# A change to a kernel

A Trainium2 kernel in Tile. Each change is traced through the code before it is run; then its result is given, and at the end why.

## The inputs

From the reference program:

~~~python
D_MODEL = 1024
BATCH = 1
SEQ = 512
DEPTH = 1
CHUNK = 64
M_HEADS = 4
M_HEAD_DIM = 256
M_WIDTH = M_HEADS * M_HEAD_DIM
SB_HEADS = 8
SB_HEAD_DIM = 128
SB_WIDTH = SB_HEADS * SB_HEAD_DIM
CONV_WIDTH = 4
Q_BLOCK = 128
N_BRANCH = 2
EPS = 1e-6
SPLIT_SIZES = (M_WIDTH, M_WIDTH, M_WIDTH,
               M_HEADS, M_HEADS,
               M_WIDTH, M_WIDTH,
               SB_WIDTH, SB_WIDTH, SB_WIDTH,
               SB_WIDTH,
               N_BRANCH * D_MODEL)
IN_COLS = 5 * M_WIDTH + 2 * M_HEADS + 4 * SB_WIDTH + N_BRANCH * D_MODEL
kernel_name = "hybrid_mlstm_stickbreaking_gated_merge"
_drawn_inputs = setup_inputs
def setup_inputs(seed: int = 0) -> dict:
    key = jax.random.key(seed)
    ks = jax.random.split(key, 13)
    f32 = jnp.float32
    x = jax.random.normal(ks[0], (BATCH, SEQ, D_MODEL), f32)
    norm_w = 1.0 + 0.02 * jax.random.normal(ks[1], (D_MODEL,), f32)
    w_in = jax.random.normal(ks[2], (D_MODEL, IN_COLS), f32) * D_MODEL ** -0.5
    b_in = 0.02 * jax.random.normal(ks[3], (IN_COLS,), f32)
    f_start = 3 * M_WIDTH + M_HEADS
    b_in = b_in.at[f_start:f_start + M_HEADS].add(jnp.linspace(3.0, 6.0, M_HEADS, dtype=f32))
    conv_w = jax.random.normal(ks[4], (CONV_WIDTH, 2 * M_WIDTH), f32) * CONV_WIDTH ** -0.5
    conv_b = 0.02 * jax.random.normal(ks[5], (2 * M_WIDTH,), f32)
    mlstm_norm_w = 1.0 + 0.02 * jax.random.normal(ks[6], (M_WIDTH,), f32)
    sb_q_norm_w = 1.0 + 0.02 * jax.random.normal(ks[7], (SB_HEAD_DIM,), f32)
    sb_k_norm_w = 1.0 + 0.02 * jax.random.normal(ks[8], (SB_HEAD_DIM,), f32)
    w_proj_m = jax.random.normal(ks[9], (M_WIDTH, D_MODEL), f32) * M_WIDTH ** -0.5
    w_proj_s = jax.random.normal(ks[10], (SB_WIDTH, D_MODEL), f32) * SB_WIDTH ** -0.5
    w_out = jax.random.normal(ks[11], (D_MODEL, D_MODEL), f32) * D_MODEL ** -0.5
    return {"x": x, "norm_w": norm_w, "w_in": w_in, "b_in": b_in,
            "conv_w": conv_w, "conv_b": conv_b, "mlstm_norm_w": mlstm_norm_w,
            "sb_q_norm_w": sb_q_norm_w, "sb_k_norm_w": sb_k_norm_w,
            "w_proj_m": w_proj_m, "w_proj_s": w_proj_s, "w_out": w_out}
def setup_inputs(seed=0):
    import zlib
    import numpy as np
    out = dict(_drawn_inputs(seed))
    spreads = {}
    factors = {'norm_w': 5.746,
     'conv_b': 8.0,
     'mlstm_norm_w': 8.0,
     'sb_q_norm_w': 8.0,
     'sb_k_norm_w': 8.0}
    for name, (base, spread) in spreads.items():
        noise = np.random.default_rng([zlib.crc32(name.encode()), seed]).standard_normal(out[name].shape)
        drawn = base * np.exp(spread * noise) if base else spread * noise
        out[name] = __import__('jax').numpy.asarray(drawn.astype(out[name].dtype))
    for name, factor in factors.items():
        out[name] = (out[name] * factor).astype(out[name].dtype)
    return out
~~~

## The kernel

This version passes the check below. Parts that the changes do not touch are left out, as marked.

~~~python
from contextlib import ExitStack
import concourse.bass as bass
import concourse.tile as tile
from concourse import mybir
from concourse._compat import with_exitstack
from concourse.masks import make_identity
F32 = mybir.dt.float32
FR = mybir.dt.float32r
BF = mybir.dt.bfloat16
AF = mybir.ActivationFunctionType
OP = mybir.AluOpType
D = 1024
T = 512
KT = 8
TB = 4
NQK = 18
EPS = 1e-6
C_MQ, C_MK, C_MV, C_MI, C_MF, C_MO, C_MZ = 0, 1024, 2048, 3072, 3076, 3080, 4104
C_SQ, C_SK, C_SV, C_SZ, C_GM, C_GS = 5128, 6152, 7176, 8200, 9224, 10248
SB_START = [10, 13, 16, 19, 31, 33, 36, 39]
M_START = [52, 56, 70, 76]
GATES_PREP, GATES_START = 3, 4
TURNED = {("q", 0), ("q", 1), ("k", 1)}
REST = {11, 16, 20, 23, 24, 32, 44, 64}
AHEAD, LOADS = 2, 4
@with_exitstack
def tile_hybrid_layer(
    ctx: ExitStack,
    tc: tile.TileContext,
    x: bass.AP,
    norm_w: bass.AP,
    w_in: bass.AP,
    b_in: bass.AP,
    conv_w: bass.AP,
    conv_b: bass.AP,
    mlstm_norm_w: bass.AP,
    sb_q_norm_w: bass.AP,
    sb_k_norm_w: bass.AP,
    w_proj_m: bass.AP,
    w_proj_s: bass.AP,
    w_out: bass.AP,
    out: bass.AP,
):
    nc = tc.nc
    xf = x.flatten_outer_dims()
    of = out.flatten_outer_dims()
    def pool(name, bufs=1, **k):
        return ctx.enter_context(tc.tile_pool(name=name, bufs=bufs, **k))
    cst = pool("cst")
    hp = pool("hp")
    sp = pool("sp")
    mp = pool("mp")
    tiny = pool("tiny", 4)
    psd = pool("psd", 4, space=bass.MemoryType.PSUM)
    psa = pool("psa", 4, space=bass.MemoryType.PSUM)
    ctx.enter_context(tc.manual_schedule())
    BUFS = {"stg": 3, "wh": 3, "wl": 3, "tmp": 2, "acc": 1, "om": 3, "P5": 2, "A": 4,
            "qk": 9, "vh": 5, "vl": 5, "y": 16, "brow": 1}
    MISC = {"om", "tmp", "acc", "brow", "stg"}
    def blk(tag, dt=F32, shape=(512,), name=None, p=128):
        where = mp if tag in MISC else sp
        return where.tile([p] + list(shape), dt, name=name or tag, tag=tag, bufs=BUFS[tag])
    def two(tag, dt=F32, name=None):
        t = blk(tag, dt, (2, 512), name=name)
        return t[:, 0, :], t[:, 1, :]
    def dense_ps():
        return psd.tile([128, 512], F32, name="dps", tag="dps")
    def att_ps():
        return psa.tile([128, 512], F32, name="aps", tag="aps")
    def mm3(ps, ah, al, bh, bl, first, last):
        nc.tensor.matmul(ps, ah, bh, start=first, stop=False)
        nc.tensor.matmul(ps, ah, bl, start=False, stop=False)
        nc.tensor.matmul(ps, al, bh, start=False, stop=last)
    def split(src, hi, lo):
        nc.scalar.activation(hi, src, AF.Copy)
        nc.vector.tensor_tensor(lo, src, hi.bitcast(F32), op=OP.subtract)
    class Unit:
        def __init__(self, src, c0, rows=None):
            if rows is None:
                self.ap = src[:, c0:c0 + 128].rearrange("(k p) c -> p k c", p=128)
                self.shape = [KT, 128]
            else:
                self.ap = src[rows:rows + 256, c0:c0 + 512].rearrange("(k p) c -> p k c", p=128)
                self.shape = [2, 512]
            self.slow = None
            self.heavy = False
            self.by_dma = False
        def load(self, tag="stg"):
            self.st = blk(tag, shape=self.shape)
            nc.sync.dma_start(self.st, self.ap)
        def split(self):
            self.wh = blk("wh", FR, self.shape)
            self.wl = blk("wl", FR, self.shape)
            if self.by_dma:
                nc.scalar.activation(self.wh, self.st, AF.Copy)
                nc.scalar.activation(self.wl, self.st, AF.Copy, scale=-1.0)
                nc.gpsimd.dma_start(out=self.wl, in_=self.st, accum_op=OP.add)
            else:
                split(self.st, self.wh, self.wl)
    units = []
    def chan_group(src, c0, n, mov, evac, slow=None):
        for ct in range(n // 128):
            u = Unit(src, c0 + 128 * ct)
            def mm(half, u=u, ct=ct):
                if half == 0:
                    u.ps = dense_ps()
                for k in range(4 * half, 4 * half + 4):
                    mh, ml = mov(k)
                    mm3(u.ps, u.wh[:, k, :], u.wl[:, k, :], mh, ml, k == 0, k == KT - 1)
            u.mm = mm
            u.evac = lambda u=u, ct=ct: evac(ct, u.ps)
            u.slow = slow
            units.append(u)
    def tok_group(src, c0, sta, evac, first=False, b0=None, row=None):
        ps = [None] * TB
        n0 = len(units)
        def evacs(ps):
            rest = None
            for tb in range(TB):
                then = evac(tb, ps[tb])
                if rest:
                    rest()
                rest = then
            if rest:
                rest()
        if row is not None:
            later.setdefault(n0 + (0 if first else 2), []).append(lambda: row.append(bias_row(b0)))
        if first:
            for tb in range(TB):
                u = Unit(src, c0, 256 * tb)
                u.evac = lambda tb=tb: evac(tb, f_ps[tb])
                units.append(u)
            return
        for g in range(4):
            u = Unit(src, c0, 256 * g)
            def mm(half, u=u, g=g):
                for tb in (2 * half, 2 * half + 1):
                    if g == 0:
                        ps[tb] = dense_ps()
                    for i in range(2):
                        k = 2 * g + i
                        sh, sl = sta(k, tb)
                        mm3(ps[tb], sh, sl, u.wh[:, i, :], u.wl[:, i, :], k == 0, k == KT - 1)
            u.mm = mm
            u.heavy = g == 3
            u.evac = (lambda: evacs(ps)) if g == 3 else (lambda: None)
            units.append(u)
    def h_mov(k):
        return hh[:, k, :], hl[:, k, :]
    def h_sta(k, tb):
        ts = slice(tb * 128, (tb + 1) * 128)
        return hh[:, k, ts], hl[:, k, ts]
    later = {}
    now = [0]
    def defer(n, fn):
        later.setdefault(now[0] + n, []).append(fn)
    x_t = []
    def load_x(tb):
        xt = sp.tile([128, D], F32, name="x", tag="A", bufs=4)
        n = D // 2 if tb == 0 else D
        for c in range(0, D, n):
            nc.sync.dma_start(xt[:, c:c + n], xf[tb * 128:(tb + 1) * 128, c:c + n])
        x_t.append(xt)
    load_x(0)
    v_rows = blk("y", shape=(128,), p=98, name="v_rows")
    b_rows = blk("y", shape=(128,), p=56, name="b_rows")
    def rows(dst, lo, src, n):
        nc.sync.dma_start(dst[lo:lo + n, :], src.rearrange("(r p) -> r p", p=128))
    rows(v_rows, 0, norm_w, 8)
    ident = cst.tile([128, 128], F32, name="ident")
    make_identity(nc, ident)
    mhalf = cst.tile([128, 8], F32, name="mhalf")
    nc.gpsimd.memset(mhalf, -0.5)
    vec = cst.tile([128, 98], F32, name="vec")
    bvec = cst.tile([128, 56], F32, name="bvec")
    qkw = cst.tile([128, 1], F32, name="qkw")
    gbias = cst.tile([36, 1], F32, name="gbias")
    nw_t = cst.tile([128, 8], F32, name="nw_t")
    def norm_vec():
        vp = att_ps()
        nc.tensor.transpose(vp[:, 0:8], v_rows[0:8, :], ident[0:8, 0:8])
        nc.vector.tensor_copy(nw_t, vp[:, 0:8])
    def load_vecs():
        for j in range(4):
            rows(v_rows, 8 + 16 * j, conv_w[j], 16)
        rows(v_rows, 72, conv_b, 16)
        rows(v_rows, 88, mlstm_norm_w, 8)
        rows(v_rows, 96, sb_q_norm_w, 1)
        rows(v_rows, 97, sb_k_norm_w, 1)
        rows(b_rows, 0, b_in[0:2048], 16)
        rows(b_rows, 16, b_in[C_MO:C_MO + 2048], 16)
        rows(b_rows, 32, b_in[C_SZ:C_SZ + 3072], 24)
        nc.gpsimd.memset(gbias, 0.0)
        nc.sync.dma_start(gbias[0:4, :], b_in[C_MI:C_MI + 4].rearrange("(p o) -> p o", o=1))
        nc.sync.dma_start(gbias[32:36, :], b_in[C_MF:C_MF + 4].rearrange("(p o) -> p o", o=1))
    def turn_vecs():
        vp = att_ps()
        nc.tensor.transpose(vp[:, 0:98], v_rows, ident[0:98, 0:98])
        nc.tensor.transpose(vp[:, 98:154], b_rows, ident[0:56, 0:56])
        nc.vector.tensor_copy(vec, vp[:, 0:98])
        nc.vector.tensor_copy(bvec, vp[:, 98:154])
        nc.vector.scalar_tensor_tensor(qkw, vec[:, 96:97], 128 ** -0.5, vec[:, 97:98],
                                       op0=OP.mult, op1=OP.mult)
    def cw(j, ct):
        return vec[:, 8 + 16 * j + ct:9 + 16 * j + ct]
    def cb(ct):
        return vec[:, 72 + ct:73 + ct]
    def mnw(ct):
        return vec[:, 88 + ct:89 + ct]
    def bias(ct):
        return bvec[:, ct:ct + 1]
    hh = hp.tile([128, KT, T], FR, name="hh", tag="hh")
    hl = hp.tile([128, KT, T], FR, name="hl", tag="hl")
    def rstd(dst, ssq, n, eps):
        nc.gpsimd.tensor_scalar(dst, ssq, 1.0 / n, eps, op0=OP.mult, op1=OP.add)
        nc.gpsimd.tensor_tensor(dst, dst, mhalf[:, 0:dst.shape[1]], op=OP.pow)
    def x_scale(tb):
        xs = tiny.tile([128, 4], F32, name="xs", bufs=2)
        ssq, r = xs[:, 0:2], xs[:, 2:3]
        xn = x_t[tb]
        junk = blk("om", BF, (D,), name="junk")
        if tb == 0:
            for i in range(2):
                c = slice(i * D // 2, (i + 1) * D // 2)
                nc.scalar.activation(junk[:, c], xn[:, c], AF.Square, accum_out=ssq[:, i:i + 1])
            nc.gpsimd.tensor_tensor(ssq[:, 0:1], ssq[:, 0:1], ssq[:, 1:2], op=OP.add)
        else:
            nc.scalar.activation(junk, xn, AF.Square, accum_out=ssq[:, 0:1])
        rstd(r, ssq[:, 0:1], D, EPS)
        nc.vector.tensor_scalar(xn, xn, r, None, op0=OP.mult)
    def x_turn(tb):
        ts = slice(tb * 128, (tb + 1) * 128)
        xn = x_t[tb]
        for g in range(2):
            ks = slice(4 * g, 4 * g + 4)
            tp = att_ps()
            for j in range(4):
                kt = g * 4 + j
                nc.tensor.transpose(tp[:, j * 128:(j + 1) * 128], xn[:, kt * 128:(kt + 1) * 128], ident)
            dh = hh[:, ks, ts]
            nc.vector.tensor_tensor(dh, tp.rearrange("p (k t) -> p k t", k=4),
                                    nw_t[:, ks].unsqueeze(2).to_broadcast([128, 4, 128]), op=OP.mult)
            for j in range(4):
                k = 4 * g + j
                nc.vector.scalar_tensor_tensor(hl[:, k, ts], tp[:, j * 128:(j + 1) * 128], nw_t[:, k:k + 1],
                                               hh[:, k, ts].bitcast(F32), op0=OP.mult, op1=OP.subtract)
    def bias_row(c0):
        b = blk("brow")
        nc.sync.dma_start(b, bass.AP(tensor=b_in.tensor, offset=b_in.offset + c0, ap=[[0, 128], [1, 512]]))
        return b
    y_s = [None] * 8
    y_m = [None] * 8
    done = set()
    class SbSet:
        def __init__(self, s):
            self.s = s
            self.raw = {"q": [], "k": []}
            self.r = []
            self.v = []
            self.tz = {"q": [], "k": []}
        def z_group(self):
            def evac(ct, ps):
                sg = blk("tmp")
                b = bias(32 + 4 * self.s + ct)
                nc.scalar.activation(sg, ps, AF.Sigmoid, bias=b)
                t = blk("y", name="ys")
                nc.vector.scalar_tensor_tensor(t, ps, b, sg, op0=OP.add, op1=OP.mult)
                y_s[4 * self.s + ct] = t
            chan_group(w_in, C_SZ + 512 * self.s, 512, h_mov, evac)
        def qk_group(self, name, c0):
            row = []
            half = []
            def evac(tb, ps):
                if tb % 2 == 0:
                    half.extend(two("qk", name=name + "raw"))
                t = half[tb]
                nc.vector.tensor_tensor(t, ps, row[0], op=OP.add)
                self.raw[name].append(t)
                def norm():
                    ssq = tiny.tile([128, 4], F32, name="ssq", bufs=2)
                    rr = tiny.tile([128, 8], F32, name="r" + name, bufs=8 if name == "q" else 4)
                    r = rr[:, 0:4]
                    junk = blk("acc", BF, (128,), name="sqj")
                    for h in range(4):
                        nc.scalar.activation(junk, t[:, h * 128:(h + 1) * 128], AF.Square,
                                             accum_out=ssq[:, h:h + 1])
                    rstd(r, ssq, 128, EPS)
                    if name == "q":
                        rn = rr[:, 4:8]
                        nc.gpsimd.tensor_scalar(rn, r, -1.0, None, op0=OP.mult)
                        self.r.append((r, rn))
                        if (name, self.s) in TURNED and tb == TB - 1:
                            defer(1, lambda: self.turn(name, 0))
                    else:
                        def scale():
                            for h in range(4):
                                hs = slice(h * 128, (h + 1) * 128)
                                nc.vector.tensor_scalar(t[:, hs], t[:, hs], r[:, h:h + 1], None, op0=OP.mult)
                            if tb == TB - 1:
                                if (name, self.s) in TURNED:
                                    self.turn(name, 0)
                                else:
                                    done.add(("k", self.s))
                        defer(1, scale)
                if tb < 2 or name == "q" and self.s == 0:
                    norm()
                else:
                    defer(1, norm)
            tok_group(w_in, c0 + 512 * self.s, h_sta, evac, name == "q" and self.s == 0, c0 + 512 * self.s, row)
        def turn(self, name, g):
            ty = sp.tile([128, 8, TB, 32], F32, name="ty", tag="A", bufs=4)
            for tb in range(TB):
                nc.vector.transpose(ty[:, :, tb, :],
                                    self.raw[name][tb][:, 256 * g:256 * g + 256].rearrange("p (x j) -> p x j", j=32))
            def move():
                tz = blk("qk", F32, (2, 4, 128), name="tz")
                self.tz[name].append(tz)
                src = ty.rearrange("p (h b) i j -> p b h (i j)", h=2)
                for b in range(4):
                    for a in range(4):
                        q = nc.gpsimd if self.s and a % 2 else nc.sync
                        q.dma_start(tz[32 * b:32 * b + 32, :, a, :], src[32 * a:32 * a + 32, b])
            defer(1, move)
            if g == 0:
                defer(1 if name == "k" else 2, lambda: self.turn(name, 1))
            elif name == "k":
                defer(3, lambda: done.add(("k", self.s)))
        def v_group(self):
            row = []
            def evac(tb, ps):
                t = blk("tmp")
                nc.vector.tensor_tensor(t, ps, row[0], op=OP.add)
                vh = blk("vh", FR, (576,))[:, 0:512]
                vl = blk("vl", FR)
                nc.scalar.activation(vh, t, AF.Copy)
                self.v.append((vh, vl))
                if tb == TB - 1:
                    done.add(("v", self.s))
                return lambda: nc.vector.tensor_tensor(vl, t, vh.bitcast(F32), op=OP.subtract)
            tok_group(w_in, C_SV + 512 * self.s, h_sta, evac, False, C_SV + 512 * self.s, row)
        def head(self, h):
            hs = slice(h * 128, (h + 1) * 128)
            tr = []
            for name in ("q", "k"):
                th, tl = own = two("qk", FR, name=name + "tt")
                if (name, self.s) in TURNED:
                    tp = self.tz[name][h // 2][:, h % 2].rearrange("p a (i j) -> p i a j", j=32)
                    th, tl = [x.rearrange("p (i a j) -> p i a j", a=4, j=32) for x in own]
                    if name == "q" and h % 2 == 0:
                        z = self.tz[name][h // 2]
                        nc.vector.tensor_scalar(z, z, qkw, None, op0=OP.mult)
                else:
                    tp = att_ps()
                    for tb in range(TB):
                        nc.tensor.transpose(tp[:, tb * 128:(tb + 1) * 128], self.raw[name][tb][:, hs], ident)
                if name == "q" and not (name, self.s) in TURNED:
                    nc.scalar.activation(th, tp, AF.Copy, scale=qkw)
                    nc.vector.scalar_tensor_tensor(tl, tp, qkw, th.bitcast(F32), op0=OP.mult, op1=OP.subtract)
                else:
                    split(tp, th, tl)
                tr.append(own)
            yield
            (qh, ql), (kh, kl) = tr
            a_all = sp.tile([128, 1280], F32, name="a_all", tag="A", bufs=4)
            a_t = [a_all[:, 64 * i * (i + 1):64 * (i + 1) * (i + 2)] for i in range(TB)]
            def score(i, zp):
                n = (i + 1) * 128
                ts = slice(i * 128, n)
                mm3(zp, qh[:, ts], ql[:, ts], kh[:, 0:n], kl[:, 0:n], True, True)
            def weigh(i, zp):
                n = (i + 1) * 128
                ts = slice(i * 128, n)
                r, rn = self.r[i]
                om = blk("om", shape=(516,))
                be = a_t[i]
                nc.scalar.activation(om[:, 0:n], zp, AF.Sigmoid, scale=rn[:, h:h + 1])
                nc.gpsimd.memset(om[:, n:n + 1], 1.0)
                nc.gpsimd.affine_select(out=om[:, ts], in_=om[:, ts], compare_op=OP.is_gt, fill=1.0,
                                        base=0, channel_multiplier=1, pattern=[[-1, 128]])
                nc.scalar.activation(be, zp, AF.Sigmoid, scale=r[:, h:h + 1])
                nc.gpsimd.affine_select(out=be[:, ts], in_=be[:, ts], compare_op=OP.is_gt, fill=0.0,
                                        base=0, channel_multiplier=1, pattern=[[-1, 128]])
                back = om[:, 0:n][:, ::-1]
                nc.vector.tensor_tensor_scan(back, back, back, 1.0, op0=OP.mult, op1=OP.bypass)
                nc.vector.tensor_tensor(be, be, om[:, 1:n + 1], op=OP.mult)
            z3, z01 = att_ps(), att_ps()
            score(3, z3)
            score(0, z01[:, 0:128])
            score(1, z01[:, 128:384])
            weigh(3, z3)
            weigh(0, z01[:, 0:128])
            yield
            slot = {}
            for j in range(TB):
                for i in range(j, TB):
                    slot[i, j] = len(slot)
            ay = sp.tile([128, 4, 10, 32], F32, name="ay", tag="A", bufs=4)
            def blocks(i):
                for j in range(i + 1):
                    nc.vector.transpose(ay[:, :, slot[i, j], :],
                                        a_t[i][:, j * 128:(j + 1) * 128].rearrange("p (a j) -> p a j", j=32))
            z2 = att_ps()
            score(2, z2[:, 0:384])
            blocks(3)
            blocks(0)
            weigh(1, z01[:, 128:384])
            weigh(2, z2[:, 0:384])
            yield
            for i in (1, 2):
                blocks(i)
            yield
            az = sp.tile([128, 4, 10, 32], F32, name="az", tag="P5", bufs=2)
            for b in range(4):
                for a in range(4):
                    nc.sync.dma_start(az[32 * a:32 * a + 32, b, :, :], ay[32 * b:32 * b + 32, a, :, :])
                if b == 1:
                    yield
            yield
            yield
            while not ("v", self.s) in done:
                yield
            a_parts = {}
            def turn(js):
                n0, n1 = slot[js[0], js[0]], slot[TB - 1, js[-1]] + 1
                at = (n1 - n0) * 128
                ah, al = blk("y", FR, name="ath"), blk("y", FR, name="atl")
                split(az[:, :, n0:n1, :].rearrange("p b i j -> p i b j"),
                      *[x[:, 0:at].rearrange("p (i b j) -> p i b j", b=4, j=32) for x in (ah, al)])
                for j in js:
                    o, n = (slot[j, j] - n0) * 128, T - j * 128
                    a_parts[j] = ah[:, o:o + n], al[:, o:o + n]
            turn((0,))
            turn((1,))
            yield
            op = att_ps()
            def apply(j):
                vh, vl = self.v[j]
                mm3(op[:, j * 128:], vh[:, hs], vl[:, hs], *a_parts[j], j == 0, j == TB - 1)
            apply(0)
            apply(1)
            turn((2, 3))
            yield
            apply(2)
            apply(3)
            y = y_s[4 * self.s + h]
            nc.vector.tensor_tensor(y, op, y, op=OP.mult)
    NH = 4
    sel = cst.tile([128, NH, 128], FR, name="sel")
    rb2 = cst.tile([128, T], FR, name="rb2")
    c_lag = [cst.tile([128, TB, NH], F32, name=f"c_lag{k}") for k in range(TB)]
    em = cst.tile([128, TB, NH], F32, name="em")
    gst = blk("y", shape=(KT, 8), name="gst")
    wg_t = []
    def gates_fill():
        wg = blk("P5", FR, (KT, 128), name="wg")
        nc.gpsimd.memset(wg.bitcast(F32), 0.0)
        sel32 = blk("y", shape=(NH, 128), name="sel32", p=36)
        nc.gpsimd.memset(sel32, 1.0)
        for r in (slice(0, 4), slice(32, 36)):
            nc.gpsimd.affine_select(out=sel32[r], in_=sel32[r], compare_op=OP.is_equal, fill=0.0, base=0,
                                    channel_multiplier=1, pattern=[[-1, 4], [0, 128]])
        nc.gpsimd.memset(sel.bitcast(F32), 0.0)
        nc.gpsimd.memset(rb2.bitcast(F32), 0.0)
        wg_t.extend([wg, sel32])
    def gates_prep():
        wg, sel32 = wg_t
        for c in range(2):
            src = gst[:, :, 4 * c:4 * c + 4]
            nc.vector.tensor_copy(wg[:, :, 32 * c:32 * c + 4], src)
            nc.vector.tensor_tensor(wg[:, :, 64 + 32 * c:68 + 32 * c], src,
                                    wg[:, :, 32 * c:32 * c + 4].bitcast(F32), op=OP.subtract)
        nc.vector.tensor_copy(sel[0:4], sel32[0:4])
        nc.vector.tensor_copy(sel[32:36], sel32[32:36])
    def gates():
        def row(name, p=4):
            return blk("y", name=name, p=p)
        wg = wg_t[0]
        ps = att_ps()
        for k in range(KT):
            nc.tensor.matmul(ps, wg[:, k, :], hh[:, k, :], start=k == 0, stop=False)
            nc.tensor.matmul(ps, wg[:, k, :], hl[:, k, :], start=False, stop=k == KT - 1)
        g1 = row("g1", 36)
        nc.scalar.activation(g1, ps[64:100, :], AF.Copy)
        g2 = row("g2", 36)
        nc.vector.scalar_tensor_tensor(g2, ps[0:36, :], gbias, g1, op0=OP.add, op1=OP.add)
        gi = g2[0:4, :]
        yield
        fp = att_ps()
        for j in range(TB):
            nc.tensor.transpose(fp[:, 4 * j:4 * j + 4], g2[32:36, j * 128:(j + 1) * 128], ident[32:36, 32:36])
        def col(name):
            return tiny.tile([128, 16], F32, name=name, bufs=1)
        f, u, w, p = col("gf"), col("gu"), col("gw"), col("gp")
        nc.vector.tensor_copy(f, fp[:, 0:16])
        nc.scalar.activation(u, f, AF.Abs)
        nc.scalar.activation(u, u, AF.Exp, scale=-1.0)
        nc.scalar.activation(w, u, AF.Sigmoid)
        yield
        nc.vector.tensor_scalar(w, u, 2.0, None, op0=OP.add)
        nc.vector.reciprocal(w, w)
        nc.vector.tensor_tensor(u, u, w, op=OP.mult)
        nc.vector.tensor_tensor(w, u, u, op=OP.mult)
        nc.vector.tensor_scalar(p, w, 2.0 / 17, 2.0 / 15, op0=OP.mult, op1=OP.add)
        for c in (13, 11, 9, 7, 5, 3, 1):
            nc.vector.tensor_tensor(p, p, w, op=OP.mult)
            nc.vector.tensor_scalar(p, p, 2.0 / c, None, op0=OP.add)
        nc.vector.tensor_tensor(u, u, p, op=OP.mult)
        nc.vector.scalar_tensor_tensor(f, f, 0.0, u, op0=OP.min, op1=OP.subtract)
        yield
        lp = att_ps()
        for j in range(TB):
            nc.tensor.transpose(lp[0:4, j * 128:(j + 1) * 128], f[:, 4 * j:4 * j + 4], ident)
        f = row("gl")
        nc.vector.tensor_copy(f, lp[0:4, :])
        yield
        m = row("gm")
        nc.vector.tensor_tensor_scan(m, f, gi, 0.0, op0=OP.add, op1=OP.max)
        msk = row("gk")
        nc.vector.memset(msk, 1.0)
        nc.vector.memset(msk.rearrange("p (b t) -> p b t", b=TB)[:, :, 0:1], 0.0)
        b = row("gp")
        nc.vector.tensor_tensor_scan(b, msk, f, 0.0, op0=OP.mult, op1=OP.add)
        yield
        rb = row("gu")
        nc.vector.tensor_tensor(rb, b, m, op=OP.subtract)
        nc.vector.tensor_copy(rb2[0:4], rb)
        nc.vector.tensor_tensor(rb2[32:36], rb, rb2[0:4].bitcast(F32), op=OP.subtract)
        c = row("gw")
        nc.vector.tensor_tensor(c, gi, b, op=OP.subtract)
        ones4 = row("ones4")
        bend = ones4[:, 128:144].rearrange("p (x h) -> p x h", h=NH)
        ones4 = ones4[:, 0:128]
        for h in range(NH):
            nc.vector.tensor_scalar(bend[:, :, h:h + 1],
                                    b.rearrange("p (x t) -> p x t", x=TB)[:, :, 127:128],
                                    ident[0:4, h:h + 1], None, op0=OP.mult)
        nc.vector.memset(ones4, 1.0)
        yield
        tp = att_ps()
        for j in range(TB):
            js = slice(j * 128, (j + 1) * 128)
            nc.tensor.transpose(tp[:, 4 * j:4 * j + 4], c[:, js], ident[0:4, 0:4])
            nc.tensor.transpose(tp[:, 16 + 4 * j:20 + 4 * j], m[:, js], ident[0:4, 0:4])
        bb = att_ps()
        nc.tensor.matmul(bb[:, 0:16], ones4, bend.rearrange("p x h -> p (x h)"), start=True, stop=True)
        nc.vector.tensor_copy(c_lag[0], tp[:, 0:16].rearrange("p (j h) -> p j h", h=NH))
        nc.vector.tensor_copy(em, tp[:, 16:32].rearrange("p (j h) -> p j h", h=NH))
        bs = cst.tile([128, TB, NH], F32, name="bs")
        nc.vector.tensor_copy(bs, bb[:, 0:16].rearrange("p (j h) -> p j h", h=NH))
        for k in range(1, TB):
            n = TB - k
            nc.vector.tensor_tensor(c_lag[k][:, 0:n, :], c_lag[k - 1][:, 0:n, :],
                                    bs[:, k - 1:k - 1 + n, :], op=OP.add)
    P_OFF = [0, 512, 896, 1152]
    class MPair:
        def __init__(self, p):
            self.p = p
            self.prev = lambda: None
            self.tr = {"q": [], "k": []}
            self.v = []
        def o_group(self):
            def evac(ct, ps):
                t = blk("y", name="ym")
                nc.scalar.activation(t, ps, AF.Sigmoid, bias=bias(16 + 4 * self.p + ct))
                y_m[4 * self.p + ct] = t
            chan_group(w_in, C_MO + 512 * self.p, 512, h_mov, evac)
        def z_group(self):
            def evac(ct, ps):
                sg = blk("tmp")
                b = bias(24 + 4 * self.p + ct)
                y = y_m[4 * self.p + ct]
                nc.scalar.activation(sg, ps, AF.Sigmoid, bias=b)
                nc.vector.scalar_tensor_tensor(sg, ps, b, sg, op0=OP.add, op1=OP.mult)
                nc.vector.scalar_tensor_tensor(y, sg, mnw(4 * self.p + ct), y, op0=OP.mult, op1=OP.mult)
            chan_group(w_in, C_MZ + 512 * self.p, 512, h_mov, evac)
        def qk_group(self, name, c0, o):
            def evac(ct, ps):
                ch = o + 4 * self.p + ct
                t = blk("tmp")
                nc.scalar.activation(t, ps, AF.Identity, bias=bias(ch))
                self.prev()
                acc = blk("acc")
                nc.vector.tensor_scalar(acc, t, cw(3, ch), cb(ch), op0=OP.mult, op1=OP.add)
                for j in (1, 2, 3):
                    nc.vector.scalar_tensor_tensor(acc[:, j:], t[:, 0:T - j], cw(3 - j, ch), acc[:, j:],
                                                   op0=OP.mult, op1=OP.add)
                self.prev()
                nc.scalar.activation(t, acc, AF.Sigmoid)
                def mult():
                    nc.vector.scalar_tensor_tensor(t, acc, 1.0 if name == "q" else 0.0625, t,
                                                   op0=OP.mult, op1=OP.mult)
                    def high():
                        th, tl = two("qk", FR, name="m%st" % name)
                        nc.scalar.activation(th, t, AF.Copy)
                        self.tr[name].append((th, tl))
                        def low():
                            nc.vector.tensor_tensor(tl, t, th.bitcast(F32), op=OP.subtract)
                            if ct == 3:
                                done.add(("m" + name, self.p))
                        self.prev = low
                    self.prev = high
                self.prev = mult
                if ct == 3 and name == "k":
                    def flush():
                        for _ in range(3):
                            self.prev()
                        self.prev = lambda: None
                    defer(1, flush)
            chan_group(w_in, c0 + 512 * self.p, 512, h_mov, evac, lambda: self.prev())
        def v_group(self):
            row = []
            def evac(tb, ps):
                t = blk("tmp", shape=(2, 256))
                nc.vector.tensor_tensor(t, ps.rearrange("p (h e) -> p h e", h=2),
                                        row[0].rearrange("p (h e) -> p h e", h=2), op=OP.add)
                vh = blk("vh", FR, (576,))
                vl = blk("vl", FR, (2, 256))
                nc.gpsimd.memset(vh[:, 256:258].bitcast(F32), 1.0)
                dh = vh[:, 0:516].rearrange("p (h e) -> p h e", h=2)[:, :, 0:256]
                nc.scalar.activation(dh, t, AF.Copy)
                self.v.append((vh, vl))
                return lambda: nc.vector.tensor_tensor(vl, t, dh.bitcast(F32), op=OP.subtract)
            tok_group(w_in, C_MV + 512 * self.p, h_sta, evac, False, C_MV + 512 * self.p, row)
        def head(self, h):
            hd = 2 * self.p + h
            qt = self.tr["q"][2 * h:2 * h + 2]
            kt = self.tr["k"][2 * h:2 * h + 2]
            rp = att_ps()
            nc.tensor.matmul(rp, sel[:, hd, :], rb2, start=True, stop=True)
            rbc = blk("om", shape=(516,))
            nc.vector.tensor_copy(rbc[:, 0:T], rp)
            w_all = blk("P5", shape=(1280,), name="w_all")
            for j in range(TB):
                lo = j * 128
                w = w_all[:, P_OFF[j]:P_OFF[j] + T - lo]
                nc.gpsimd.affine_select(out=w[:, 0:128], in_=rbc[:, lo:lo + 128], compare_op=OP.is_ge,
                                        fill=-1e30, base=0, channel_multiplier=-1, pattern=[[1, 128]])
            yield
            if hd == 0:
                nc.scalar.activation(em, em, AF.Exp, scale=-1.0)
            for j in range(TB):
                lo = j * 128
                w = w_all[:, P_OFF[j]:P_OFF[j] + T - lo]
                for i in range(j, TB):
                    s = slice((i - j) * 128, (i - j + 1) * 128)
                    src = w[:, s] if i == j else rbc[:, i * 128:(i + 1) * 128]
                    nc.scalar.activation(w[:, s], src, AF.Exp, bias=c_lag[i - j][:, j, hd:hd + 1])
            yield
            p_all = [sp.tile([128, 1280], FR, name="p_all", tag="A", bufs=4) for _ in range(2)]
            pp = {}
# ... lines 651 to 666 left out
            score((0,))
            yield
            score((1,))
            score((2, 3))
            yield
            hns = blk("P5", shape=(TB, 256), name="hns")
            def num(i):
# ... lines 674 to 683 left out
                st = tiny.tile([128, 4], F32, name="hst", bufs=3)
# ... lines 685 to 689 left out
                rstd(r, ssq, 256, EPS)
                nc.gpsimd.tensor_tensor(r, r, dn, op=OP.mult)
                return lambda: nc.scalar.activation(hn, sum_v, AF.Copy, scale=r)
            ht = sp.tile([128, 8, TB, 32], F32, name="ht", tag="A", bufs=4)
            def turn(i):
                nc.vector.transpose(ht[:, :, i, :], hns[:, i, :].rearrange("p (x j) -> p x j", j=32))
            scale = [num(0), num(1)]
            for i in (2, 3):
                yield
                for fn in scale:
                    fn()
# ... lines 701 to 703 left out
                scale = [num(i)]
            yield
            scale[0]()
            turn(2)
            yield
            turn(3)
            yield
            hz = sp.tile([128, 2, T], F32, name="hz", tag="A", bufs=4)
            src = ht.rearrange("p (d a) i j -> p a d (i j)", d=2)
            for a in range(4):
                for b in range(4):
                    nc.sync.dma_start(hz[32 * a:32 * a + 32, :, 128 * b:128 * b + 128],
                                      src[32 * b:32 * b + 32, a])
            yield
            yield
            for d in range(2):
                y = y_m[2 * hd + d].rearrange("p (i b j) -> p i b j", i=TB, b=4)
# ... lines 721 to 742 left out
    def gs_tile(ct):
        if ct < 4:
            tag = ("brow", "om", "om", "acc")[ct]
            gs_t.append(blk(tag, shape=(516 if tag == "om" else 512,), name="gs")[:, 0:512])
        elif ct % 2 == 0:
            gs_t.extend(two("qk", name="gs"))
        return gs_t[ct]
    def gm_tile(ct):
        if ct % 2 == 0:
            gm_t.extend(two("qk", name="gm"))
        return gm_t[ct]
    def gate_group(c0, o, tile_of):
        def evac(ct, ps):
            nc.scalar.activation(tile_of(ct), ps, AF.Sigmoid, bias=bias(o + ct))
        chan_group(w_in, c0, D, h_mov, evac)
# ... lines 758 to 762 left out
    def split_y(src, dst, k):
        th, tl = dst[k]
        split(src[k], th, tl)
    def y_early(k):
        def run():
            ysp[k] = (blk(*(("vl", FR) if k == 4 else ("vh", FR, (576,))), name="ysh")[:, 0:512],
                      blk(*(("vl", FR) if k < 4 else ("vh", FR, (576,))), name="ysl")[:, 0:512])
            split_y(y_s, ysp, k)
        return run
    def y_big():
        big["h"] = hp.tile([128, 8, T], FR, name="yh", tag="hh")
        big["l"] = hp.tile([128, 8, T], FR, name="yl", tag="hl")
    def y_late(src, dst, k, at):
        def run():
            if not big:
                y_big()
            dst[k] = big["h"][:, at, :], big["l"][:, at, :]
            split_y(src, dst, k)
        return run
    def y_own(k):
        def run():
            ymp[k] = blk("y", FR, name="ymh"), blk("y", FR, name="yml")
            split_y(y_m, ymp, k)
        return run
    def ps_evac(ct, ps):
        nc.vector.tensor_tensor(gs_t[ct], ps, gs_t[ct], op=OP.mult)
# ... lines 789 to 815 left out
    def s_turn(which, j):
        if not s_t:
            s_t[12] = hp.tile([128, 8, T], FR, name="s12", tag="hh")
            s_t[34] = hp.tile([128, 8, T], FR, name="s34", tag="hl")
        split(gs_t[4 + j] if which == 12 else gm_t[j], s_t[which][:, j, :], s_t[which][:, 4 + j, :])
    def w_load(name, g, tag):
        r, c = {"B11": (0, 0), "B12": (0, 512), "B21": (512, 0), "B22": (512, 512)}[name]
        where = mp if tag == "stg" else sp
        t = where.tile([128, 2, 512], F32, name=name, tag=tag, bufs=BUFS[tag])
        nc.sync.dma_start(t, w_out[r + 256 * g:r + 256 * g + 256, c:c + 512].rearrange("(k p) c -> p k c", p=128))
        raw[name, g] = t
    def slab(name, g, i):
        x = raw[name, g]
        return x[i] if isinstance(x, list) else x[:, i, :]
    def t3(g):
        d = raw["T3", g] = raw["B12", g]
        nc.vector.tensor_tensor(d, raw["B22", g], d, op=OP.subtract)
    def t2(g):
        raw["T2", g] = [blk("vl", name="t2") for _ in range(2)]
        for i in range(2):
            nc.vector.tensor_tensor(raw["T2", g][i], raw["T3", g][:, i, :], raw["B11", g][:, i, :], op=OP.add)
    def t1(g):
        raw["T1", g] = [blk("vh", shape=(576,), name="t1")[:, 0:512] for _ in range(2)]
        for i in range(2):
            nc.vector.tensor_tensor(raw["T1", g][i], raw["B22", g][:, i, :], raw["T2", g][i], op=OP.subtract)
    def t4(g):
        d = raw["T4", g] = raw["B21", g]
        for i in range(2):
            nc.vector.tensor_tensor(d[:, i, :], d[:, i, :], raw["T2", g][i], op=OP.subtract)
    def a_sta(k0, t0):
        return lambda k, tb: [m[:, t0 + 128 * tb:t0 + 128 * tb + 128] for m in merged[k0 + k]]
    def s_sta(which):
        o = 256 * ((which - 1) % 2)
        def sta(k, tb):
            c = slice(o + 128 * tb, o + 128 * tb + 128)
            t = s_t[12 if which <= 2 else 34]
            return t[:, k, c], t[:, 4 + k, c]
        return sta
    xr = {}
    def load_xr(first):
        for n, (g, tb) in enumerate([(0, 0), (0, 1), (1, 0), (1, 1), (1, 2), (1, 3), (0, 2), (0, 3)]):
            if n // 2 != first:
                continue
            tag = ["om", "om", "om", "acc", "tmp", "tmp", "brow", "vh"][n]
            t = blk(tag, shape=({"om": 516, "vh": 576}.get(tag, 512),), name="xr")[:, 0:512]
            nc.sync.dma_start(t, xf[tb * 128:(tb + 1) * 128, g * 512:(g + 1) * 512])
            xr[g, tb] = t
    bank = {}
    class Product:
        def __init__(self, p, sta, name, g, ps, tag=None, evac=None):
            self.p, self.sta, self.name, self.g, self.ps, self.tag = p, sta, name, g, ps, tag
            self.slow = None
            self.heavy = False
            self.evac = evac if g else lambda: None
        def load(self):
            if self.tag:
                w_load(self.name, self.g, self.tag)
        def split(self):
            self.wh = blk("wh", FR, (2, 512))
            self.wl = blk("wl", FR, (2, 512))
            x = raw[self.name, self.g]
            if isinstance(x, list):
                for i in range(2):
                    split(x[i], self.wh[:, i, :], self.wl[:, i, :])
            else:
                split(x, self.wh, self.wl)
        def mm(self, tb):
            if self.g == 0:
                bank[self.p, tb] = self.ps()
            for i in range(2):
                k = 2 * self.g + i
                sh, sl = self.sta(k, tb)
                mm3(bank[self.p, tb], sh, sl, self.wh[:, i, :], self.wl[:, i, :], k == 0, k == 3)
    def add(g, tb, src, store=False, n=512):
        t = xr[g, tb]
        for c in range(0, 512, n):
            nc.vector.tensor_tensor(t[:, c:c + n], src[:, c:c + n], t[:, c:c + n], op=OP.add)
            if store:
                (nc.scalar if c else nc.sync).dma_start(
                    of[tb * 128:(tb + 1) * 128, g * 512 + c:g * 512 + c + n], t[:, c:c + n])
    def add_dma(g, tb, src):
        nc.gpsimd.dma_start(out=xr[g, tb], in_=src, accum_op=OP.add)
    u = []
    def p1():
        uu = blk("stg", shape=(2, 512), name="u")
        for tb in range(2):
            u.append(uu[:, tb, :])
            nc.scalar.activation(u[tb], bank[1, tb], AF.Copy)
            add_dma(0, tb, u[tb])
    def p2():
        for tb in range(2):
            add(0, tb, bank[2, tb], True)
    def p6():
        for tb in range(2):
            nc.vector.tensor_tensor(u[tb], u[tb], bank[6, tb], op=OP.add)
            add_dma(1, tb, u[tb])
    def p5():
        for tb in range(2):
            add(1, 2 + tb, bank[5, tb])
        for tb in range(2):
            add(1, tb, bank[5, tb])
    def p7():
        for tb in range(2):
            nc.vector.tensor_tensor(u[tb], u[tb], bank[7, tb], op=OP.add)
            add_dma(0, 2 + tb, u[tb])
        for tb in range(2):
            add(1, 2 + tb, u[tb], True)
    def p4():
        for tb in range(2):
            add(0, 2 + tb, bank[4, tb], True)
    def p3():
        for tb in range(2):
            add(1, tb, bank[3, tb], True, n=256 if tb else 512)
# ... lines 929 to 938 left out
    def at(c, fn, *a):
        later.setdefault(n_proj + c, []).append(lambda: fn(*a))
# ... lines 941 to 954 left out
    def first_split(i, low=None):
        u = units[i]
        his = two("qk", FR, name="fh")
        for j in range(2):
            hi, lo = his[j], blk("y", FR, name="fl")
            nc.scalar.activation(hi, u.st[:, j, :], AF.Copy)
            (low or nc.vector).tensor_tensor(lo, u.st[:, j, :], hi.bitcast(F32), op=OP.subtract)
            f_w.append((hi, lo))
# ... lines 963 to 968 left out
    load_x(3)
    nc.sync.dma_start(gst, w_in[:, C_MI:C_MI + 8].rearrange("(k p) c -> p k c", p=128))
    load_vecs()
    idle = two("qk", FR, name="idle")[0]
    nc.vector.memset(idle.bitcast(F32), 0.0)
    wp = dense_ps()
    def warm(n):
        for _ in range(n):
            nc.tensor.matmul(wp, idle[:, 0:128], idle, start=True, stop=True)
# ... lines 978 to 982 left out
    x_turn(0)
    first_split(1, nc.gpsimd)
    x_scale(1)
    first_split(2)
    first_split(3, nc.gpsimd)
    f_ps = []
    def first_mm(tb):
        def mm(half):
            if half == 0:
                f_ps.append(dense_ps())
            for k in range(4 * half, 4 * half + 4):
                sh, sl = h_sta(k, tb)
                wh, wl = f_w[k]
                nc.tensor.matmul(f_ps[tb], sh, wh, start=k == 0, stop=False)
                nc.tensor.matmul(f_ps[tb], sl, wh, start=False, stop=False)
                nc.tensor.matmul(f_ps[tb], sh, wl, start=False, stop=k == KT - 1)
        return mm
# ... lines 1000 to 1005 left out
    for s in (0, 1):
        for h in range(4):
            pend.append((SB_START[4 * s + h], 1,
                         lambda s=s: ("k", s) in done, lambda s=s, h=h: sets[s].head(h)))
    for p in (0, 1):
# ... lines 1011 to 1020 left out
    N = len(units)
    count = {"loaded": 4, "ready": 4}
    def fetch(n):
        while count["loaded"] < min(N, n):
            units[count["loaded"]].load()
            count["loaded"] += 1
    def ahead(c):
        while count["ready"] < min(N, c + AHEAD + 1):
            fetch(count["ready"] + 1)
            units[count["ready"]].split()
            count["ready"] += 1
        fetch(c + LOADS + 1)
    for c in range(N):
        now[0] = c
        if 0 < c < TB:
            ahead(c)
        if c and units[c - 1].slow:
            units[c - 1].slow()
            ahead(c)
# ... lines 1040 to 1059 left out
        for e in list(pend):
            if c >= e[0] and e[2]():
                pend.remove(e)
                g = e[3]()
# ... lines 1064 to 1069 left out
    units[N - 1].evac()
    assert not act and not pend and not later, (act, pend, later)
_INS = ["x", "norm_w", "w_in", "b_in", "conv_w", "conv_b", "mlstm_norm_w",
        "sb_q_norm_w", "sb_k_norm_w", "w_proj_m", "w_proj_s", "w_out"]
_OUTS = [((1, 512, 1024), "float32")]
def kernel(**inputs):
# ... lines 1076 to 1082 left out
    for name in _INS:
        a = _np.ascontiguousarray(inputs[name])
        arrays[f"in_{name}_dram"] = a
        args.append(nc.dram_tensor(f"in_{name}_dram", a.shape, _mybir.dt.from_np(a.dtype), kind="ExternalInput").ap())
    for i, (shape, dtype) in enumerate(_OUTS):
        dt = _mybir.dt.from_np(_np.dtype(dtype))
        args.append(nc.dram_tensor(f"out_{i}_dram", shape, dt, kind="ExternalOutput").ap())
# ... lines 1090 to 1094 left out
~~~

## The check

Each version is built for the chip and then run in the instruction-level simulator with its race detector on. The run must end, and the outputs must be finite and agree with the reference within bounds. A version can fail by a data race, a semaphore race, a deadlock, NaN or inf, wrong values, a read of memory that it has not written, or a refusal by the build. The simulator fills memory that was never written with NaN and refuses most reads of bytes that still belong to an earlier tile. Tile gives a tile its slot at its first write; tiles of one tag take their slots in the order in which the code first writes them, while other ready work may be reordered; a deadlock over slots is found when the kernel is built. The race detector takes semaphore waits and drains, with what follows from them, as order. Queue order serves between TensorE's matmuls and transposes, except in the row-tile case below; on another engine it does not order a compute instruction's write after an earlier compute instruction's read, whatever the distance. It also counts as data races, when nothing orders them, two engines on one PSUM bank and 32-partition quadrant, reads included; two matmuls from different row tiles of one tiling mode into one bank and quadrant; and two Pool instructions in which different Q7 cores both read or both write the same 16 partitions, the cores being counted from each operand's start partition. A wait on an engine's compute instruction covers its earlier compute instructions. Most reads of SBUF or PSUM bytes last written under another tensor's name are refused, padding included.

## Change 1, to the kernel above

~~~diff
--- before.py
+++ after.py
@@ -17,7 +17,7 @@
 EPS = 1e-6
 C_MQ, C_MK, C_MV, C_MI, C_MF, C_MO, C_MZ = 0, 1024, 2048, 3072, 3076, 3080, 4104
 C_SQ, C_SK, C_SV, C_SZ, C_GM, C_GS = 5128, 6152, 7176, 8200, 9224, 10248
-SB_START = [10, 13, 16, 19, 31, 33, 36, 39]
+SB_START = [10, 13, 16, 19, 30, 32, 34, 36]
 M_START = [52, 56, 70, 76]
 GATES_PREP, GATES_START = 3, 4
 TURNED = {("q", 0), ("q", 1), ("k", 1)}
@@ -412,7 +412,8 @@
             az = sp.tile([128, 4, 10, 32], F32, name="az", tag="P5", bufs=2)
             for b in range(4):
                 for a in range(4):
-                    nc.sync.dma_start(az[32 * a:32 * a + 32, b, :, :], ay[32 * b:32 * b + 32, a, :, :])
+                    q = nc.gpsimd if self.s else nc.sync
+                    q.dma_start(az[32 * a:32 * a + 32, b, :, :], ay[32 * b:32 * b + 32, a, :, :])
                 if b == 1:
                     yield
             yield
@@ -432,6 +433,8 @@
             turn((0,))
             turn((1,))
             yield
+            if self.s:
+                yield
             op = att_ps()
             def apply(j):
                 vh, vl = self.v[j]
@@ -440,8 +443,11 @@
             apply(1)
             turn((2, 3))
             yield
+            if self.s:
+                yield
             apply(2)
             apply(3)
+            yield
             y = y_s[4 * self.s + h]
             nc.vector.tensor_tensor(y, op, y, op=OP.mult)
     NH = 4
~~~

### Trace

1. The diff, hunk by hunk.
 - `SB_START`: set 1 heads start at 30, 32, 34, 36 instead of 31, 33, 36, 39.
 - `az` DMAs: for set 1 all 16 go to the `nc.gpsimd` queue; tag `P5`, 2 slots.
 - After `turn((1,))`: one more `yield` for set 1, before `op` (PSUM tag `aps`, 4 banks).
 - After `turn((2, 3))`: one more `yield` for set 1.
 - After `apply(3)`: one more `yield` for both sets, before `y` (tag `y`) is written.

2. Steps of a set 1 head, counted from the printed yields. s0: qk splits. s1: `a_all`, `z3`, `z01`. s2: `ay`, `z2`, `weigh(1)`, `weigh(2)`. s3: `blocks`. s4: `az` first written (b = 0, 1). s5: b = 2, 3. s6: empty. s7: `turn((0,))`, `turn((1,))`. s8: new, empty. s9: `op`, apply 0 and 1, `turn((2, 3))`. s10: new, empty. s11: apply 2 and 3. s12: multiply. Before, `turn((2, 3))` stood at s8 and the multiply at s9. The stepping loop and the use of `REST` are left out; one step per unit is the reading of the `1` in `pend`.

3. Start at 30: is K ready? `e[2]()` tests `("k", s) in done`, so an early start number only delays a head. A late head 0 moves closer to head 2. No uninitialised read follows.

4. Tag `A`, 4 slots. `a_all` lives s1 to s3, `ay` s2 to s5. At c = 35: `ay` of head 0, `a_all` and `ay` of head 1, `a_all` of head 2, four. At 37 the same with heads 1, 2, 3. It closes at exactly four.

5. Tag `qk`, 9 slots. Four `tz` tiles plus two per head, heads two apart and read until s2: 4 + 2 + 2 = 8. Closed for the heads themselves.

6. PSUM `aps`, 4 banks. `op` now lives s9 to s12. Head 0 holds one from 39 to 42, head 1 from 41 to 44. Head 3's `z2` is finished at 38. Two to three banks; closed. Set 0: `op` lives s8 to s10, starts three apart; head 1 at 14 opens `z3`, `z01`, before head 0's `op` at 18. At 20, head 0 ends with `op` while head 3 opens `z3`, `z01` after its own q transposes were read: three, and closed.

7. PSUM bank conflicts and order: the multiply reads `op` after `apply(3)`, a dependency Tile tracks. The moved DMAs copy F32 to F32, dim 0 steps partitions, and SWDGE takes plain copies; legal. Values are untouched.

8. Tag `P5`, `bufs=2`. `az` lives from s4 to its last read in `turn((2, 3))`. Before: head 0 from 35 to 39, head 1 from 37 to 41, head 2 from 40, head 3 from 43; never more than two. Now: head 0 from 34 to 39, head 1 from 36 to 41, head 2 from 38. Can the third be written at 38? Both slots are held: head 0's last read comes at 39, head 1's at 41. A common pause at 32 delays head 0 rather than head 2, so it does not help.

9. Does that only stall, or close a cycle? Head 2's DMA at c = 38 is issued on the Pool queue and waits for head 0's `turn((2, 3))`. Head 3, started at 36, is at s2 in the same c = 38 and follows head 2 in start order. Its `weigh(1)` and `weigh(2)` issue `nc.gpsimd.memset` and `affine_select`, behind the waiting DMA on the in-order Pool issue stream. `tensor_tensor_scan` on VectorE needs those results. Head 0's split at 39 ends in `nc.vector.tensor_tensor(lo, ...)`, behind that scan; the Trainium skill's PSUM page gives the VectorE queue as strict FIFO. So the DMA waits for the split, the split for the scan, the scan for the Pool select, and the select for the DMA.

10. Could reordering save it? `tc.manual_schedule()` is entered, and the slot request comes in code before the release. If the hidden loop stepped twice per unit, or stepped head 3 before head 2, the cycle could vanish; that part is unseen. Four units between heads 0 and 2 against five steps of `az` life is the deciding count.

11. Weighing: `A`, `qk`, PSUM, legality and values close. The `P5` slots do not: three `az` tiles overlap in two slots, and the Pool queue links the wait back to itself. The forecast is a slot deadlock found at build.

Verdict before the run: it deadlocks (chance of passing: 13 in 100).

### Result

The version deadlocked.

~~~text
DeadlockException: Deadlock detected!
Tile az_2829 (needed by I-2830, InstDMACopy from kernel.py::416) is waiting for a slot of tag 'P5' of pool 'sp' (bufs=2); all of that tag's slots are held by az_2574, az_2661.
Tile stg_2944 (needed by I-2945, InstDMACopy from kernel.py::90) is waiting for a slot of tag 'stg' (without tag= or offset=, a tile's tag is its name) of pool 'mp' (bufs=3); all of that tag's slots are held by stg_2726, stg_2806, stg_2888.
If the tiles on a line above must be live at the same time, raise bufs= for their tag or give some of them another tag.
  line 1096, in kernel: with _tile.TileContext(nc) as tc:
~~~

## Trying a fix

Steps 8 and 9 found it: az_2829 is head 2's, az_2574 and az_2661 those of heads 0 and 1, filling `bufs=2` of `P5`; stg_2944 is a later wait. Shorter lives and wider starts must release head 0 first. The second pause likewise stretches tag `y`.

~~~diff
--- before.py
+++ after.py
@@ -18,5 +18,5 @@
 C_MQ, C_MK, C_MV, C_MI, C_MF, C_MO, C_MZ = 0, 1024, 2048, 3072, 3076, 3080, 4104
 C_SQ, C_SK, C_SV, C_SZ, C_GM, C_GS = 5128, 6152, 7176, 8200, 9224, 10248
-SB_START = [10, 13, 16, 19, 30, 32, 34, 36]
+SB_START = [10, 13, 16, 19, 30, 32, 35, 38]
 M_START = [52, 56, 70, 76]
 GATES_PREP, GATES_START = 3, 4
@@ -434,6 +434,4 @@
             turn((1,))
             yield
-            if self.s:
-                yield
             op = att_ps()
             def apply(j):
@@ -444,6 +442,4 @@
             turn((2, 3))
             yield
-            if self.s:
-                yield
             apply(2)
             apply(3)
~~~

Each `az` now lives from its fifth step to its ninth. Head 0 releases at 38, or likely 39 if 32 is a pause; head 2 asks at 39, head 3 at 42, after head 1. The `y` tiles of a head again go after two steps. A tie at 39 rests on start order, which is unseen. Earlier starts still press `qk`, and the longer `op` holds a bank. The counts favour passing. Chance of passing: 77 in 100.

The patched version passed the check.

The run confirms that releasing `az` sooner, with heads 2 and 3 later, cures the slot deadlock for the check; no chip ran it. It gives up both set 1 pauses and part of the earlier starts, but keeps the Pool queue and the last `yield`. No hunk was tested alone, so the removal of the second pause, aimed at `y`, is not proven necessary. The pause at 32 was a guess at left-out lines.

## Why change 1 failed

A slot request that comes in code before the release of the slots it needs must not hold up the work that leads to that release. The check's text has deadlocks over slots found at the build. Before the change, the shorter stay between first write and last read and the wider starts kept every third `az` request behind a release. The Pool queue closes the cycle only as a likely reading, since the message does not spell it out.

On a chip. The build stops while the instructions are being ordered, so no program exists and nothing reaches a chip.

The trace in hindsight. Step 8 decided it, by counting three `az` lives in two slots; step 9 gave a plausible closing chain, which the message does not spell out.

Step 6 is false at "after its own q transposes were read": for set 0 `("q", 0)` is in `TURNED`, so only k is transposed through PSUM. Its bank count stands.

Step 8's "A common pause at 32 delays head 0 rather than head 2", the one step per unit of step 2, and the stepping order in steps 9 and 10 rested on left-out lines. The result settles step 10's doubt: the hidden loop did not dissolve the cycle. The patched version keeps the Pool DMAs, so that queue alone was not the fault.

To carry over. When head starts are moved closer or a yield is inserted between a tile's first write and its last read, recount each tag's first-write and last-read steps against its `bufs`, and follow what is queued behind the waiting DMA on its issuing engine.
